# A change to a kernel

A Trainium2 kernel in raw Bass. Each change is traced through the code before it is run; then its result is given, and at the end why.

## The inputs

From the reference program:

~~~python
D_MODEL = 1024
BATCH = 1
SEQ = 1024
DEPTH = 1
DEC_BATCH = 8
DEC_SEQ = 1
PAST_LEN = 2048
PAGE_SIZE = 128
HEAD_DIM = 64
N_Q_HEADS = 8
N_KV_HEADS = 2
GQA_GROUP = N_Q_HEADS // N_KV_HEADS
WINDOW = 128
ROT_DIM = HEAD_DIM // 4
ROPE_THETA = 500000.0
N_HGRN_HEADS = 8
HGRN_DK = 64
HGRN_DV = 64
HGRN_CHUNK = 64
D_ATTN = N_Q_HEADS * HEAD_DIM
D_KV = N_KV_HEADS * HEAD_DIM
D_HGRN_K = N_HGRN_HEADS * HGRN_DK
D_HGRN = N_HGRN_HEADS * HGRN_DV
D_MIX = D_ATTN + D_HGRN
IN_SPLITS = (D_ATTN, D_KV, D_KV, D_HGRN_K, D_HGRN_K, D_HGRN, D_HGRN)
IN_COLS = sum(IN_SPLITS)
D_FF = 2816
EPS = 1e-6
NEG_INF = -1e30
kernel_name = "hymba_swa_sink_hgrn2_macaron_step"
_drawn_inputs = setup_inputs
def setup_inputs(seed: int = 0) -> dict:
    key = jax.random.key(seed)
    ks = jax.random.split(key, 24)
    f32 = jnp.float32
    def w(k, shape, fan_in):
        return jax.random.normal(k, shape, f32) * fan_in ** -0.5
    def gain(k, shape):
        return 1.0 + 0.05 * jax.random.normal(k, shape, f32)
    win_keep = min(WINDOW, PAST_LEN)
    return {
        "x_prompt": jax.random.normal(ks[0], (BATCH, SEQ, D_MODEL), f32),
        "x_sample": jax.random.normal(ks[1], (DEC_BATCH, DEC_SEQ, D_MODEL), f32),
        "cache_win_k": jax.random.normal(ks[2], (DEPTH, DEC_BATCH, win_keep, N_KV_HEADS, HEAD_DIM), f32),
        "cache_win_v": jax.random.normal(ks[3], (DEPTH, DEC_BATCH, win_keep, N_KV_HEADS, HEAD_DIM), f32),
        "state_hgrn": 0.3 * jax.random.normal(ks[4], (DEPTH, DEC_BATCH, N_HGRN_HEADS, HGRN_DK, HGRN_DV), f32),
        "ffn1_pre_g": gain(ks[5], (DEPTH, D_MODEL)),
        "ffn1_post_g": gain(ks[6], (DEPTH, D_MODEL)),
        "ffn1_w_gu": w(ks[7], (DEPTH, D_MODEL, 2 * D_FF), D_MODEL),
        "ffn1_w_down": w(ks[8], (DEPTH, D_FF, D_MODEL), D_FF),
        "mix_pre_g": gain(ks[9], (DEPTH, D_MODEL)),
        "mix_post_g": gain(ks[10], (DEPTH, D_MODEL)),
        "w_in": w(ks[11], (DEPTH, D_MODEL, IN_COLS), D_MODEL),
        "attn_sinks": 0.5 * jax.random.normal(ks[12], (DEPTH, N_Q_HEADS), f32),
        "hgrn_lb": 0.1 * jax.random.normal(ks[13], (DEPTH + 1, D_HGRN_K), f32),
        "hgrn_out_g": gain(ks[14], (DEPTH, HGRN_DV)),
        "w_out": w(ks[15], (DEPTH, D_MIX, D_MODEL), D_MIX),
        "ffn2_pre_g": gain(ks[16], (DEPTH, D_MODEL)),
        "ffn2_post_g": gain(ks[17], (DEPTH, D_MODEL)),
        "ffn2_w_gu": w(ks[18], (DEPTH, D_MODEL, 2 * D_FF), D_MODEL),
        "ffn2_w_down": w(ks[19], (DEPTH, D_FF, D_MODEL), D_FF),
    }
def setup_inputs(seed=0):
    import zlib
    import numpy as np
    out = dict(_drawn_inputs(seed))
    spreads = {}
    factors = {'attn_sinks': 8.0, 'ffn2_post_g': 3.614}
    for name, (base, spread) in spreads.items():
        noise = np.random.default_rng([zlib.crc32(name.encode()), seed]).standard_normal(out[name].shape)
        drawn = base * np.exp(spread * noise) if base else spread * noise
        out[name] = __import__('jax').numpy.asarray(drawn.astype(out[name].dtype))
    for name, factor in factors.items():
        out[name] = (out[name] * factor).astype(out[name].dtype)
    return out
~~~

## The kernel

This version passes the check below. Parts that the changes do not touch are left out, as marked.

~~~python
from contextlib import ExitStack
import numpy as np
import concourse.bass as bass
from concourse import mybir
F32 = mybir.dt.float32
F32R = mybir.dt.float32r
U32 = mybir.dt.uint32
BF16 = mybir.dt.bfloat16
ALU = mybir.AluOpType
ACT = mybir.ActivationFunctionType
AX_X = mybir.AxisListType.X
P = 128
D_MODEL, D_FF = 1024, 2816
N_PROMPT, N_SAMPLE, PAST_LEN = 1024, 8, 2048
TOK = N_PROMPT + N_SAMPLE
NG = 3
GW = TOK // NG
KT = D_MODEL // P
HT = D_FF // P
HEAD, N_HEADS, N_KV, GQA = 64, 8, 2, 4
WINDOW, ROT, THETA = 128, 16, 500000.0
EPS, NEG = 1e-6, -2.0 ** 100
CH = 128
N_CH = N_PROMPT // CH
TPH = 4
POOL_TILES = 3
IN_TILES = 22
F_MIN = 2.0 ** -32
LEVELS = (8, 16, 32, 64)
SUB = 8
FFN_STEPS = HT // 2
FFN_GRANULES, FFN_UNITS = 6, 4 * NG + NG * KT
G_IN = FFN_STEPS * FFN_GRANULES
G_OUT = G_IN + IN_TILES
OUT_TILES = NG * KT
G_FFN2 = G_OUT + OUT_TILES
U_IN = FFN_STEPS * FFN_UNITS
U_OUT = U_IN + NG * IN_TILES
U_FFN2 = U_OUT + NG * KT
UNIT_CREDIT, EVAC_CREDIT, READY_CREDIT = FFN_UNITS, NG, 3
T_K, T_V, T_Q, T_F, T_G = 0, 1, 2, 6, 18
# ... lines 42 to 44 left out
BODIES, BODY_UNITS = 8, 5
V_GAIN = {"ffn1_pre": 0, "ffn1_post": 8, "mix_pre": 16, "mix_post": 24, "ffn2_pre": 32, "ffn2_post": 40}
V_LB0, V_LB1, V_OUTG, V_SINK, V_SINKP, NV = 48, 52, 56, 57, 65, 66
M_LVL, M_SUB, NM = 0, 512, 640
# ... lines 49 to 61 left out
def build(nc, ins, outs):
    ctx = ExitStack()
    with ctx:
# ... lines 65 to 70 left out
        def put(name, shape, dt, offset=None):
            size = (2 if dt == BF16 else 4) * int(np.prod(shape[1:]))
            if offset is None:
                offset = at[0]
                at[0] += (size + 31) // 32 * 32
            assert offset + size <= end, (name, offset + size - end)
            return nc.alloc_sbuf_tensor_at(name, shape, dt, offset=offset)
# ... lines 78 to 80 left out
        ident = put("ident", [P, P], F32)
        ones = put("ones", [P, P], F32)
# ... lines 83 to 86 left out
        w_hi = [put(f"w_hi{s}", [P, 1024], F32R) for s in range(2)]
        w_lo = [put(f"w_lo{s}", [P, 1024], F32R) for s in range(2)]
        x_at = at[0]
        x_hi = put("x_hi", [P, NG, KT, GW], F32R)
        x_lo = put("x_lo", [P, NG, KT, GW], F32R)
        x_end = zone = at[0]
        y = put("y", [P, NG, KT, GW], F32)
        resid = put("resid", [P, NG, KT, GW], F32)
        h_at = at[0]
        h = put("h", [P, NG, 4, GW], F32R)
        sq_bufs = [put("sq_a", [P, KT, GW], F32), put("sq_b", [P, KT, GW], F32, h_at + 4 * GW * 4)]
# ... lines 98 to 104 left out
        rms_y = put("rms_y", [P, 2, GW], F32, silu_at + (NG + 1) * GW * 4)
        at[0] = zone
        sm = put("sm", [P, 2, GQA * 2 * CH], F32)
# ... lines 108 to 112 left out
        band_b = put("band_b", [P, 2 * CH], BF16)
        A = put("A", [P, N_HEADS, CH], F32)
# ... lines 115 to 121 stand in the diff
        state = put("state", [P, TPH, HEAD], F32)
        g_end = put("g_end", [P, TPH], F32)
        mx = put("mx", [P, 2, GQA], F32)
# ... lines 125 to 127 left out
        rden = put("rden", [P, 2, GQA], F32)
        f_s = put("f_s", [P, TPH, N_SAMPLE], F32)
        kg_s = put("kg_s", [P, TPH, N_SAMPLE], F32)
        hi_s = put("hi_s", [P, TPH, N_SAMPLE], F32)
        v_s = put("v_s", [P, N_SAMPLE], F32)
        Q = put("Q", [P, TPH, TOK], F32)
        HQ = put("HQ", [P, TPH, TOK], F32)
        fk_at = at[0]
        FK = put("FK", [P, 5, TOK], F32)
        KR = put("KR", [P, TOK], F32)
        F, KG, HI, v_raw, HG = (FK[:, 0], FK[:, 3]), (FK[:, 1], FK[:, 4]), FK[:, 2], FK[:, 4], FK[:, 0:4]
# ... lines 139 to 147 left out
        x2_hi, x2_lo = x_at + 4 * 2 * KT * GW, x_at + 4 * (NG + 2) * KT * GW
        state_s = put("state_s", [P, TPH, N_SAMPLE, HEAD], F32, x2_hi)
        k_win_s = put("k_win_s", [P, N_SAMPLE, WINDOW], F32, x2_lo)
        v_win_s = put("v_win_s", [P, N_SAMPLE, P], F32, x2_lo + 4096)
        kv_s = put("kv_s", [P, TPH, N_SAMPLE, HEAD], F32, fk_at + 4 * 4 * TOK)
        s_at = [zone + 4 * (NG + 1) * KT * GW]
        def scratch(name, shape):
            buf = put(name, shape, F32, s_at[0])
            s_at[0] += 4 * int(np.prod(shape[1:]))
# ... lines 157 to 168 stand in the diff
        raw_full = [sem(f"raw_full{s}") for s in range(3)]
# ... lines 170 to 182 stand in the diff
        resid_full = [sem(f"resid_full{g}") for g in range(NG)]
# ... lines 184 to 190 stand in the diff
        fold_no = {n: k for k, n in enumerate(n for n in norms if n[0] == "S")}
        y_fold_no = {n: k for k, n in enumerate(n for n in norms if n[0] == "F" and (n[1] == 1 or n[2] == 0))}
        GAIN_F = {0: half_gain[:, 0, :], 1: vecs[:, V_GAIN["mix_post"]:V_GAIN["mix_post"] + 8], 2: half_gain[:, 1, :]}
        block = ctx.enter_context(nc.Block())
        @block.sync
        def _(sp):
            sp.dma_start(resid[:, 0], ins["x"][0]).then_inc(resid_full[0], 16)
            sp.dma_start(vecs[:], ins["vecs"]).then_inc(S["consts_in"], 16)
# ... lines 199 to 240 left out
            def load_out(k, after=2):
                sp.wait_ge(S["w_ready"], G_OUT + k + after)
                sp.dma_start((o_raw if k % 3 == 2 and k < 2 * KT else raw[k % 3])[:], ins["w_out"][k % KT]).then_inc(raw_full[k % 3], 16)
# ... lines 244 to 250 stand in the diff
            sp.dma_start(o_raw[:], ins["w_out"][2]).then_inc(raw_full[2], 16)
            sp.wait_ge(S["st_done"], BODIES)
# ... lines 253 to 297 left out
        def _(pe):
            pe.sem_inc(S["unit_done"], UNIT_CREDIT)
# ... lines 300 to 426 left out
            def body(i):
# ... lines 428 to 479 left out
                def scores(h):
                    for j in range(2):
                        for n in range(2):
                            mm = nc.tensor.matmul(PS[:, 4 + n, j * w:(j + 1) * w], Q[half(n), 2 * h + j, c * CH:(c + 1) * CH],
# ... lines 484 to 498 stand in the diff
                    if h == 0:
# ... lines 500 to 503 left out
                    for a in range(na):
                        for n in range(2):
                            mm = nc.tensor.matmul(PS[half(n), 6, h * 2 * CH:(h + 1) * 2 * CH], v_tok[:, k0 + a, half(n)], pv[:, n, a],
# ... lines 507 to 576 left out
            def out_units(k0, k1):
                for k in range(k0, k1):
                    g = k // KT
                    pe.wait_ge(S["w_ready"], READY_CREDIT + G_OUT + k + 1)
                    if k % KT == 0:
                        pe.wait_ge(S["cat_lo_a"], g + 1)
                        pe.wait_ge(S["cat_lo_h"], g + 1)
                    if k == 0:
                        pe.wait_ge(S["unit_evac"], EVAC_CREDIT + U_OUT)
                    hi, lo = (o_hi, o_lo) if k % 3 == 2 and k < 2 * KT else (w_hi[k % 3], w_lo[k % 3])
                    unit(k % 3, U_OUT + k, [((hi[:, j * P:(j + 1) * P], lo[:, j * P:(j + 1) * P]),
                                             (x_hi[:, g, j, :], x_lo[:, g, j, :])) for j in range(KT)])
# ... lines 589 to 595 stand in the diff
                                              start=True, stop=True)
                mm.then_inc(S["s_scored"], 1)
            def sample_outputs():
                pe.wait_ge(S["qf_done"], 1)
                pe.wait_ge(S["smp_in"], 48)
                nc.tensor.matmul(PS[:, 7, 0:TPH * N_SAMPLE], head_ones[:], qk_s[:].rearrange("p t b -> p (t b)"), start=True, stop=True)
                for t in range(TPH):
                    for b in range(N_SAMPLE):
                        for o in range(2):
                            at_ = t * N_SAMPLE + b
                            mm = nc.tensor.matmul(PS[half(o), 6, at_:at_ + 1], state_s[half(o), t, b, :], qf[half(o), t, b:b + 1],
                                                  start=True, stop=True)
                mm.then_inc(S["s_o_done"], 1)
# ... lines 609 to 615 stand in the diff
                                              hv_s[0:N_SAMPLE, :].rearrange("b (t o v) -> b o t v", o=2, v=HEAD)[:, o],
                                              start=True, stop=True)
                mm.then_inc(S["kvp_done"], 1)
            def sample_attend():
                pe.wait_ge(S["pTs_done"], 1)
                pe.wait_ge(S["vrow_in"], 16)
                for b in range(N_SAMPLE):
                    for n in range(2):
                        at_ = n * N_SAMPLE + b
# ... lines 625 to 632 left out
            for j in range(TPH):
                tr = nc.tensor.transpose(PS[0:N_SAMPLE, 5, j * P:(j + 1) * P], hi_s[:, j, :], ident[:])
            tr.then_inc(S["s_turned"], 1)
            out_units(1, 2)
# ... lines 637 to 677 stand in the diff
        @block.gpsimd
        def _(pool):
            nc.gpsimd.memset(ones[:], 1.0).then_inc(S["ones_done"], 1)
# ... lines 681 to 692 left out
                def fold(g):
                    n = ("S", b + 1, g)
                    q = sq_bufs[sq_no[n]]
                    pool.wait_ge(S["sq_done"], norm_no[n] + 1)
                    nc.gpsimd.tensor_tensor(q[:, 0:KT // 2], q[:, 0:KT // 2], q[:, KT // 2:], ALU.add).then_inc(S["sq_folded"], 1)
# ... lines 698 to 738 left out
                nc.gpsimd.tensor_tensor(dd[:, 6], dd[:, 6], batch(KG[t % 2], b), ALU.mult).then_inc(S["kd_done"], 1)
# ... lines 740 to 742 left out
            for i in range(BODIES):
                body(i)
            def low_attention(g):
# ... lines 746 to 761 stand in the diff
            nc.gpsimd.tensor_tensor(state_s[:].rearrange("p t b v -> p (t b) v"), state_s[:].rearrange("p t b v -> p (t b) v"),
                                    f_s[:].rearrange("p t b -> p (t b)").unsqueeze(2).broadcast_to([P, TPH * N_SAMPLE, HEAD]),
                                    ALU.mult).then_inc(S["sdec_done"], 1)
            pool.wait_ge(S["kv_done"], 1)
# ... lines 766 to 781 stand in the diff
                    gain(o % 3, (30 if o == 2 else 41) + 2 * i + o // 3, V_GAIN["ffn2_pre"])
        @block.scalar
        def _(act):
# ... lines 785 to 809 left out
                def square_y(g):
                    act.wait_ge(S["unit_evac"], EVAC_CREDIT + y_evac[g])
                    square(("F", b, g), y[:, g])
# ... lines 813 to 818 left out
                def square_x(g):
                    square(("S", b + 1, g), resid[:, g])
# ... lines 821 to 957 left out
            def hi_attention(g):
                act.wait_ge(S["attc_done"], BODIES if g else BODIES - 1)
                nc.scalar.activation(x_hi[:, g, 0:TPH], gs(Q, g), ACT.Copy).then_inc(S["cat_hi_a"], 1)
            def hi_hgrn(g):
                act.wait_ge(S["ch_done"], g + 1)
                nc.scalar.activation(x_hi[:, g, TPH:], gs(HQ, g), ACT.Copy).then_inc(S["cat_hi_h"], 1)
            def silu_gates(g):
                nc.scalar.activation(gs(HG, g), gs(HG, g), ACT.Silu).then_inc(S["cg_done"], 1)
            def body(i):
# ... lines 967 to 972 left out
                def exponentials(h):
                    act.wait_ge(S["es_ready"], 2 * i + h + 1)
                    if i:
                        act.wait_ge(S["pt_done"], 2 * i + h - 1)
                    nc.scalar.activation(es[:, h, :], es[:, h, :], ACT.Exp).then_inc(S["es_done"], 1)
                    for q in range(GQA):
# ... lines 979 to 991 stand in the diff
                        act.wait_ge(S["att_done"], 2 * i + h)
                    nc.scalar.activation(pT[:, 0:4 * w].rearrange("p (n c) -> p n c", n=2), PS[:, 4:6, 0:2 * w],
                                         ACT.Copy).then_inc(S["ptc_done"], 1)
# ... lines 995 to 1019 left out
                nc.scalar.activation(g_end[:], gb[:, :, CH - 1], ACT.Exp).then_inc(S["gend_done"], 1)
                exponentials(0)
# ... lines 1022 to 1028 stand in the diff
                    head_log(0, 2, TPH, 6)
                    head_exp(0, 2)
                act.wait_ge(S["kdt_done"], i + 1)
                nc.scalar.activation(kdT[:], PS[:, 7, :], ACT.Copy).then_inc(S["kdtc_done"], 1)
# ... lines 1033 to 1050 stand in the diff
                act.wait_ge(S["o_done"], i + 1)
                nc.scalar.activation(batch(HQ[:, t], b), PS[:, 7, :].rearrange("p (j c) -> p j c", j=TPH),
                                     ACT.Copy).then_inc(S["oc_done"], 1)
# ... lines 1054 to 1059 left out
            ST = slice(N_PROMPT, TOK)
            def out_split(k):
                dst, src = (o_hi, o_raw) if k % 3 == 2 and k < 2 * KT else (w_hi[k % 3], raw[k % 3])
                use = (33, 33, 22)[k % 3] + k // 3
                act.wait_ge(raw_full[k % 3], 16 * use + 16)
                act.wait_ge(S["unit_done"], UNIT_CREDIT + U_OUT + k - 2)
                nc.scalar.activation(dst[:], src[:], ACT.Copy).then_inc(S["w_hi_done"], 1)
# ... lines 1067 to 1078 stand in the diff
            out_split(2)
            head_squares(1)
            act.wait_ge(S["s_turned"], 1)
# ... lines 1082 to 1085 left out
            hi_attention(1)
            act.wait_ge(S["css_done"], 3)
# ... lines 1088 to 1095 stand in the diff
            head_squares(2)
            act.wait_ge(S["s_max"], 1)
            nc.scalar.activation(st_s[0:64, 3:4], st_s[0:64, 3:4], ACT.Exp).then_inc(S["s_exp"], 1)
# ... lines 1099 to 1106 left out
            nc.scalar.activation(pT_s[:], PS[:, 3, 0:64], ACT.Copy).then_inc(S["pTs_done"], 1)
            out_split(10)
# ... lines 1109 to 1148 stand in the diff
        @block.vector
        def _(dve):
            seq = Seq(dve, S["dve_seq"])
            dve.sem_inc(S["unit_evac"], EVAC_CREDIT)
            dve.sem_inc(S["w_ready"], READY_CREDIT)
# ... lines 1154 to 1158 left out
            def split_lo(n, s):
                dve.wait_ge(S["w_hi_done"], n + 1)
                nc.vector.tensor_tensor(w_lo[s][:], raw[s][:], w_hi[s][:].bitcast(F32), ALU.subtract)\
                    .then_inc(S["w_ready"], 1)
            def fold(n):
                q = sq_bufs[sq_no[n]]
                dve.wait_ge(S["sq_done"], norm_no[n] + 1)
                nc.vector.tensor_tensor(q[:, 0:KT // 2], q[:, 0:KT // 2], q[:, KT // 2:], ALU.add).then_inc(S["y_folded"], 1)
# ... lines 1167 to 1169 left out
                nc.vector.tensor_tensor(y[:, g], y[:, g], rb, ALU.mult).then_inc(S["y_scaled"], 1)
# ... lines 1171 to 1207 left out
                            nc.vector.tensor_tensor(silu_g[:, g], PS[:, v % 3, :GW], rms[:, g], ALU.mult).then_inc(S["unit_evac"], 1)
# ... lines 1209 to 1211 left out
                            nc.vector.tensor_tensor(prod[:, g], PS[:, v % 3, :GW], rms[:, g], ALU.mult).then_inc(S["unit_evac"], 1)
# ... lines 1213 to 1258 left out
                        nc.vector.tensor_tensor(y[:, g, m, :], y[:, g, m, :], PS[:, d % 3, :GW], ALU.add).then_inc(S["unit_evac"], 1)
# ... lines 1260 to 1384 left out
            def head_scaled(g):
                dve.wait_ge(S["crms_done"], g + 1)
                nc.vector.tensor_tensor(gs(HQ, g), gs(HQ, g), c_root[:], ALU.mult).then_inc(S["co_done"], 1)
            def head_gated(g):
                dve.wait_ge(S["co_done"], g + 1)
                dve.wait_ge(S["cg_done"], g + 1)
                nc.vector.scalar_tensor_tensor(gs(HQ, g), gs(HQ, g), vecs[:, V_OUTG:V_OUTG + 1], gs(HG, g),
                                               ALU.mult, ALU.mult).then_inc(S["ch_done"], 1)
            def low_hgrn(g):
                dve.wait_ge(S["cat_hi_h"], g + 1)
                nc.vector.tensor_tensor(x_lo[:, g, TPH:], gs(HQ, g), x_hi[:, g, TPH:].bitcast(F32),
                                        ALU.subtract).then_inc(S["cat_lo_h"], 1)
            def body(i):
# ... lines 1398 to 1440 left out
                def sub_max(h):
# ... lines 1442 to 1446 left out
                    seq(nc.vector.scalar_tensor_tensor(per(mx), per(mx), HEAD ** -0.5, sinks, ALU.mult, ALU.max))
                    seq(nc.vector.tensor_scalar(nm[:, h, :], mx[:, h, :], -1.0, None, ALU.mult))
                    nc.vector.tensor_tensor(per(es), sinks, per(mx), ALU.subtract).then_inc(S["es_ready"], 1)
# ... lines 1450 to 1456 stand in the diff
                    if i:
                        dve.wait_ge(S["o_done"], i)
                    dve.wait_ge(S["gend_done"], i + 1)
# ... lines 1460 to 1502 left out
                over(1)
# ... lines 1504 to 1514 stand in the diff
                    level(i + 1, 2)
# ... lines 1516 to 1520 left out
            ST = slice(N_PROMPT, TOK)
            def out_split(k):
                hi, lo, src = (o_hi, o_lo, o_raw) if k % 3 == 2 and k < 2 * KT else (w_hi[k % 3], w_lo[k % 3], raw[k % 3])
                dve.wait_ge(S["w_hi_done"], G_OUT + k + 1)
                nc.vector.tensor_tensor(lo[:], src[:], hi[:].bitcast(F32), ALU.subtract).then_inc(S["w_ready"], 1)
            def out_evac(k):
                dve.wait_ge(S["unit_done"], UNIT_CREDIT + U_OUT + k + 1)
                nc.vector.tensor_copy(y[:, k // KT, k % KT, :], PS[:, k % 3, :GW]).then_inc(S["unit_evac"], 1)
            def scaled(g):
                dve.wait_ge(S["rms_done"], norm_no[("F", 1, g)] + 1)
                rb = rms_y[:, g % 2, :].unsqueeze(1).broadcast_to([P, KT, GW])
                nc.vector.tensor_tensor(y[:, g], y[:, g], rb, ALU.mult).then_inc(S["y_scaled"], 1)
            def added(g):
                dve.wait_ge(S["y_scaled"], NG + g + 1)
                dve.wait_ge(resid_full[g], 32)
                for m in range(KT):
                    st = nc.vector.scalar_tensor_tensor(resid[:, g, m, :], y[:, g, m, :], GAIN_F[1][:, m:m + 1],
# ... lines 1538 to 1547 stand in the diff
            nc.vector.tensor_tensor(qk_s[:], HQ[:, :, ST], kg_s[:], ALU.mult).then_inc(S["qf_done"], 1)
            dve.wait_ge(S["att_done"], 2 * BODIES)
            dve.wait_ge(S["win_out"], 32)
            nc.vector.tensor_copy(pick[0:N_SAMPLE], ident[0:N_SAMPLE, 0:N_SAMPLE].unsqueeze(2).broadcast_to([N_SAMPLE, N_SAMPLE, HEAD]))\
# ... lines 1552 to 1643 stand in the diff
    s, t = np.arange(CH)[:, None], np.arange(CH)[None]
    mixc = np.zeros((P, NM), np.float32)
    for i, b in enumerate(LEVELS):
# ... lines 1647 to 1666 left out
def kernel(**inputs):
# ... lines 1668 to 1671 left out
    arrays = {"x": c(x.reshape(NG, GW, KT, P).transpose(0, 3, 2, 1))}
# ... lines 1673 to 1683 left out
    q, k, v, hq, hf, hi, hg = np.split(w_in, np.cumsum([512, 128, 128, 512, 512, 512])[:6], axis=1)
# ... lines 1685 to 1687 left out
    arrays["w_in"] = c(w_in.reshape(KT, P, IN_TILES, P).transpose(2, 1, 0, 3)).reshape(IN_TILES, P, KT * P)
    w_out = inputs["w_out"][0]
    w_att = w_out[:512].reshape(N_KV, GQA, HEAD, D_MODEL).transpose(1, 0, 2, 3).reshape(512, D_MODEL)
# ... lines 1691 to 1697 stand in the diff
    arrays.update(tables())
    nc = bacc.Bacc("TRN2", target_bir_lowering=False, num_devices=1)
    ins = {k: nc.dram_tensor("in_" + k, v.shape, F32, kind="ExternalInput").ap() for k, v in arrays.items()}
# ... lines 1701 to 1711 left out
    sp = r["out_state"].reshape(2, HEAD, TPH, HEAD).transpose(2, 0, 1, 3).reshape(1, 1, N_HEADS, HEAD, HEAD)
# ... lines 1713 to 1717 left out
~~~

## The check

Each version is built for the chip and then run in the instruction-level simulator with its race detector on. The run must end, and the outputs must be finite and agree with the reference within bounds. A version can fail by a data race, a semaphore race, a deadlock, NaN or inf, wrong values, a read of memory that it has not written, or a refusal by the build. The simulator fills memory that was never written with NaN and refuses most reads of bytes that still belong to an earlier tile.

## Change 1, to the kernel above

~~~diff
--- before.py
+++ after.py
@@ -115,7 +115,6 @@
         v_at = at[0]
         V = put("V", [P, N_CH, P], F32)
         kdT = put("kdT", [P, TPH * CH], F32)
-        diag = put("diag", [P, GQA, CH], F32)
         v_tok = put("v_tok", [P, N_CH, P], F32)
         St = put("St", [P, 2 * TPH, HEAD], F32)
         state_at = at[0]
@@ -157,12 +156,12 @@
             assert s_at[0] <= state_at
             return buf
         hv_s = scratch("hv_s", [P, N_HEADS * HEAD])
-        pick = scratch("pick", [P, N_SAMPLE, HEAD])
         v_row = scratch("v_row", [P, P])
         sT = scratch("sT", [P, 2 * N_SAMPLE * GQA])
         pT_s = scratch("pT_s", [P, 2 * N_SAMPLE * GQA])
         p_s = scratch("p_s", [P, WINDOW])
         st_s = scratch("st_s", [P, 6])
+        pick = put("pick", [P, N_SAMPLE, HEAD], F32, zone + 4 * KT * GW)
         qf = put("qf", [P, TPH, N_SAMPLE], F32, x2_hi + 8192)
         qk_s = put("qk_s", [P, TPH, N_SAMPLE], F32, x2_hi + 8192 + 128)
         PS = ctx.enter_context(nc.psum_tensor("PS", [P, 8, 512], F32))
@@ -170,13 +169,13 @@
         for n in ("consts_in w_gained w_hi_done w_ready unit_done unit_evac x_split_lo x_split_hi x_new y_scaled "
                   "sq_done ss_done sq_folded y_folded root_done rms_done spilled gain_done ones_done y_zero silu_done "
                   "h_ready mixc_in rope_in smp_in out_in win_out sig_done fmax_done ln_done rot_done rot_read roped vtp_done "
-                  "vtok_done scan_done vt_done vc_done gend_done a_done kd_done diag_done "
+                  "vtok_done scan_done vt_done vc_done gend_done a_done kd_done divided "
                   "band_done dif0 dif1 dif2 dif3 dif4 dif5 dec0 dec1 dec2 dec3 dec4 dec5 dec6 dec7 qk0 qk1 qk2 qk3 qk4 qk7 "
                   "lvl0 lvl1 lvl2 lvl3 lvl4 "
                   "kdt_done kdtc_done o_done oc_done s_done st_done mem_zero sc_done es_ready es_done "
                   "exp_done rd_done pt_done ptc_done att_done attc_done csq_done css_done croot_done "
                   "crms_done co_done cg_done ch_done cat_hi_a cat_hi_h cat_lo_a cat_lo_h x_split_lo_late "
-                  "s_turned vrow_done hv_done vrow_in qf_done pick_done kcol_done s_scored s_o_done sT_done hqs_done sT_turned s_max s_exp "
+                  "s_turned vrow_done hv_done vrow_in qf_done pick_done kcol_done y2_sq y2_folded y2_scaled x2_half x2_hi x2_low s_scored s_o_done sT_done hqs_done sT_turned s_max s_exp "
                   "s_prob sP_turned pTs_done s_att_done s_attc_done kvp_done kv_done sdec_done snew_done half_in "
                   "h_hi_done h_lo_done dve_seq cleared").split():
             sem(n)
@@ -184,7 +183,7 @@
         S = sems
         norms = [("S", 0, g) for g in range(NG)]
         norms += [("F", 0, g) for g in range(NG)] + [("S", 1, g) for g in range(NG)]
-        norms += [("F", 1, 0), ("F", 1, 1), ("S", 2, 0), ("S", 2, 1), ("F", 1, 2), ("S", 2, 2)]
+        norms += [("F", 1, 0), ("S", 2, 0), ("F", 1, 1), ("S", 2, 1), ("F", 1, 2), ("S", 2, 2)]
         norms += [("F", 2, g) for g in range(NG)]
         norm_no = {n: i for i, n in enumerate(norms)}
         sq_no = {n: 1 if n in (("F", 0, 2), ("S", 0, 1), ("S", 1, 1), ("S", 2, 0), ("S", 2, 1), ("S", 2, 2), ("F", 2, 2)) else 0 for n in norms}
@@ -244,7 +243,7 @@
             load_out(3, 1)
             sp.wait_ge(S["unit_done"], UNIT_CREDIT + U_OUT)
             sp.dma_start(state_s[:], ins["state"]).then_inc(S["smp_in"], 16)
-            sp.dma_start(k_win_s[:, :, 0:WINDOW - 1], ins["k_cache"]).then_inc(S["smp_in"], 16)
+            sp.dma_start(k_win_s[:], ins["k_cache"]).then_inc(S["smp_in"], 16)
             sp.dma_start(v_win_s[0:WINDOW - 1], ins["v_cache"]).then_inc(S["smp_in"], 16)
             load_out(4, 1)
             sp.wait_ge(S["o_done"], BODIES)
@@ -484,15 +483,14 @@
                                                   KR[half(n), k0 * CH:(c + 1) * CH], start=False, stop=True, skip_group_check=True)
                     mm.then_inc(S["sc_done"], 1)
                 def probs_by_key(h):
-                    pe.wait_ge(S["diag_done"], 2 * i + h + 1)
+                    pe.wait_ge(S["divided"], 2 * i + h + 1)
                     pe.wait_ge(S["exp_done"], 2 * i + 2)
                     if h:
                         pe.wait_ge(S["ptc_done"], 2 * i + 1)
                     for q in range(GQA):
                         for a in range(na):
                             at_ = (q % 2) * w + a * CH
-                            mm = nc.tensor.matmul(PS[:, 4 + q // 2, at_:at_ + CH], sm[:, h, q * w + a * CH:q * w + (a + 1) * CH],
-                                                  diag[:, q, :], start=True, stop=True)
+                            mm = nc.tensor.transpose(PS[:, 4 + q // 2, at_:at_ + CH], sm[:, h, q * w + a * CH:q * w + (a + 1) * CH], ident[:])
                     mm.then_inc(S["pt_done"], 1)
                 def attend(h):
                     pe.wait_ge(S["ptc_done"], 2 * i + h + 1)
@@ -589,7 +587,6 @@
             half = lambda o: slice(HEAD * o, HEAD * (o + 1))
             def sample_scores():
                 pe.wait_ge(S["kcol_done"], 1)
-                pe.wait_ge(S["croot_done"], 3)
                 for b in range(N_SAMPLE):
                     for n in range(2):
                         mm = nc.tensor.matmul(PS[:, 4 + n, b * GQA:(b + 1) * GQA], k_win_s[half(n), b, :], Q[half(n), :, N_PROMPT + b],
@@ -609,7 +606,6 @@
             def sample_values():
                 pe.wait_ge(S["hv_done"], 1)
                 pe.wait_ge(S["pick_done"], 1)
-                pe.wait_ge(S["croot_done"], 4)
                 for b in range(N_SAMPLE):
                     for o in range(2):
                         mm = nc.tensor.matmul(PS[half(o), 4 + b // 2, 256 * (b % 2):256 * (b % 2) + 256], pick[0:N_SAMPLE, b, :],
@@ -637,41 +633,70 @@
             pe.wait_ge(S["vrow_done"], 1)
             pe.wait_ge(S["hv_done"], 1)
             head_sums(1, 0, TPH, 4)
-            out_units(2, 5)
+            out_units(2, 3)
+            pe.wait_ge(S["croot_done"], 3)
+            sample_values()
+            out_units(3, 4)
+            pe.wait_ge(S["kv_done"], 1)
+            sample_outputs()
             sample_scores()
-            sample_outputs()
-            out_units(5, 6)
+            out_units(4, 5)
             pe.wait_ge(S["sT_done"], 1)
             nc.tensor.transpose(PS[0:W, 4, 0:WINDOW], sT[:], ident[:])\
                 .then_inc(S["sT_turned"], 1)
-            out_units(6, 7)
+            out_units(5, 6)
             pe.wait_ge(S["hqs_done"], 1)
             pe.wait_ge(S["s_exp"], 2)
             head_sums(2, 0, TPH, 4)
-            out_units(7, 8)
+            out_units(6, 7)
             pe.wait_ge(S["s_prob"], 1)
             nc.tensor.transpose(PS[:, 3, 0:W], p_s[0:W, :], ident[0:W, 0:W]).then_inc(S["sP_turned"], 1)
-            out_units(8, 9)
+            out_units(7, 8)
             sample_attend()
-            sample_values()
-            out_units(9, 14)
-            pe.wait_ge(S["kv_done"], 1)
+            out_units(8, 12)
+            pe.wait_ge(S["s_attc_done"], 1)
             norm_sum(("F", 1, 0))
-            out_units(14, 18)
+            out_units(12, 17)
+            norm_sum(("S", 2, 0))
+            out_units(17, 18)
             norm_sum(("F", 1, 1))
-            out_units(18, 20)
-            norm_sum(("S", 2, 0))
-            out_units(20, OUT_TILES)
+            out_units(18, 23)
             norm_sum(("S", 2, 1))
-            def x_ready(g):
-                pe.wait_ge(S["x_split_lo"], NG * 2 + g + 1)
-                pe.wait_ge(S["x_split_lo_late"], NG * 2 + g + 1)
-            def by_then(g):
+            out_units(23, OUT_TILES)
+            def last_sum(part):
+                i = norm_no[("F", 1, 2)]
+                pe.wait_ge(S["y2_folded"], part + 1)
+                if part == 0:
+                    pe.wait_ge(S["root_done"], i - 1)
+                for m in range(2):
+                    mm = nc.tensor.matmul(PS[:, 3 + i % 2, :GW], ones[:], sq_bufs[sq_no[("F", 1, 2)]][:, KT // 2 * part + m, :],
+                                          start=(part == 0 and m == 0), stop=(part == 1 and m == 1))
+                if part:
+                    mm.then_inc(S["ss_done"], 1)
+            def pair_unit(g, o, halves=False):
                 if g == 0:
-                    norm_sum(("F", 1, 2))
-                elif g == 2:
-                    norm_sum(("S", 2, 2))
-            pair_by_group(G_FFN2, U_FFN2, x_ready, by_then)
+                    pe.wait_ge(S["w_ready"], READY_CREDIT + G_FFN2 + o + 1)
+                bank = (2 * g + o) % 3
+                pe.wait_ge(S["unit_evac"], U_FFN2 + 2 * g + o + 1)
+                for k in range(KT):
+                    if halves and k % (KT // 2) == 0:
+                        pe.wait_ge(S["x2_low"], 2 * k // KT + 1)
+                    wh, wl, vh, vl = w_hi[o][:, k * P:(k + 1) * P], w_lo[o][:, k * P:(k + 1) * P], x_hi[:, g, k, :], x_lo[:, g, k, :]
+                    nc.tensor.matmul(PS[:, bank, :GW], wh, vh, start=(k == 0), stop=False)
+                    nc.tensor.matmul(PS[:, bank, :GW], wh, vl, start=False, stop=False)
+                    mm = nc.tensor.matmul(PS[:, bank, :GW], wl, vh, start=False, stop=(k == KT - 1))
+                mm.then_inc(S["unit_done"], 1)
+            last_sum(0)
+            pe.wait_ge(S["x_split_lo_late"], NG * 2 + 1)
+            pair_unit(0, 0)
+            last_sum(1)
+            pair_unit(0, 1)
+            pe.wait_ge(S["x_split_lo_late"], NG * 2 + 2)
+            pair_unit(1, 0)
+            pair_unit(1, 1)
+            pair_unit(2, 0, halves=True)
+            norm_sum(("S", 2, 2))
+            pair_unit(2, 1)
             ffn(G_FFN2, U_FFN2, 1, 2)
             for g in range(1, NG):
                 norm_sum(("F", 2, g))
@@ -746,16 +771,6 @@
                 pool.wait_ge(S["cat_hi_a"], g + 1)
                 nc.gpsimd.tensor_tensor(x_lo[:, g, 0:TPH], Q[:, :, g * GW:(g + 1) * GW],
                                         x_hi[:, g, 0:TPH].bitcast(F32), ALU.subtract).then_inc(S["cat_lo_a"], 1)
-            def border_low(g):
-                pool.wait_ge(S["x_split_hi"], NG * 2 + g + 1)
-                t = slice(0, POOL_TILES)
-                nc.gpsimd.tensor_tensor(x_lo[:, g, t], resid[:, g, t], x_hi[:, g, t].bitcast(F32), ALU.subtract)\
-                    .then_inc(S["x_split_lo"], 1)
-            def border_fold(g):
-                n = ("S", 2, g)
-                q = sq_bufs[sq_no[n]]
-                pool.wait_ge(S["sq_done"], norm_no[n] + 1)
-                nc.gpsimd.tensor_tensor(q[:, 0:KT // 2], q[:, 0:KT // 2], q[:, KT // 2:], ALU.add).then_inc(S["sq_folded"], 1)
             low_attention(0)
             low_attention(1)
             pool.wait_ge(S["s_o_done"], 1)
@@ -766,16 +781,11 @@
             pool.wait_ge(S["sdec_done"], 1)
             nc.gpsimd.tensor_tensor(state_s[:], state_s[:], kv_s[:], ALU.add).then_inc(S["snew_done"], 1)
             low_attention(2)
-            border_low(0)
-            border_fold(0)
             gain(0, 41, V_GAIN["ffn2_pre"])
-            border_low(1)
             gain(1, 41, V_GAIN["ffn2_pre"])
-            border_fold(1)
             gain(2, 30, V_GAIN["ffn2_pre"])
             gain(0, 42, V_GAIN["ffn2_pre"])
-            border_low(2)
-            border_fold(2)
+            pool.wait_ge(S["x_new"], 2 * NG)
             nc.gpsimd.memset(y[:], 0.0).then_inc(S["y_zero"], 1)
             with pool.Fori(1, FFN_STEPS) as i:
                 for o in range(4):
@@ -979,13 +989,12 @@
                         last = nc.scalar.activation(sm[:, h, q * w:(q + 1) * w], PS[:, 4 + q // 2, (q % 2) * w:(q % 2 + 1) * w], ACT.Exp,
                                                     bias=nm[:, h, q:q + 1], scale=HEAD ** -0.5, accum_out=rsum[:, h, q:q + 1])
                     last.then_inc(S["exp_done"], 1)
-                def reciprocals(h):
+                def divide(h):
                     act.wait_ge(S["rd_done"], 2 * i + h + 1)
-                    if 2 * i + h:
-                        act.wait_ge(S["pt_done"], 2 * i + h)
                     for q in range(GQA):
-                        last = nc.scalar.activation(diag[:, q, :], ident[:], ACT.Copy, scale=rden[:, h, q:q + 1])
-                    last.then_inc(S["diag_done"], 1)
+                        part = sm[:, h, q * w:(q + 1) * w]
+                        last = nc.scalar.activation(part, part, ACT.Copy, scale=rden[:, h, q:q + 1])
+                    last.then_inc(S["divided"], 1)
                 def probs(h):
                     act.wait_ge(S["pt_done"], 2 * i + h + 1)
                     if 2 * i + h:
@@ -1022,7 +1031,7 @@
                 unit_end(0)
                 if b and t < TPH - 1:
                     logs(t + 1)
-                reciprocals(0)
+                divide(0)
                 unit_end(1)
                 if i == BODIES - 1:
                     act.wait_ge(S["css_done"], 2)
@@ -1033,18 +1042,19 @@
                 exponentials(1)
                 unit_end(2)
                 if i == BODIES - 1:
-                    act.wait_ge(S["unit_done"], UNIT_CREDIT + U_OUT - 2)
-                    hi_attention(0)
+                    act.wait_ge(S["unit_evac"], EVAC_CREDIT + U_OUT - 2)
+                    silu_gates(0)
                 probs(0)
                 if i < BODIES - 1:
                     first_decays(i + 1)
-                reciprocals(1)
+                divide(1)
                 if i < BODIES - 1:
                     decay(i + 1, 1)
+                if i == BODIES - 1:
+                    hi_attention(0)
                 unit_end(3)
                 if i == BODIES - 1:
-                    act.wait_ge(S["unit_evac"], EVAC_CREDIT + U_OUT)
-                    silu_gates(0)
+                    hi_hgrn(0)
                 probs(1)
                 if i < BODIES - 1:
                     decay(i + 1, 2)
@@ -1067,12 +1077,19 @@
             def square_y(g):
                 act.wait_ge(S["unit_evac"], EVAC_CREDIT + U_OUT + KT * (g + 1))
                 square(("F", 1, g), y[:, g])
+            half_of = lambda a: slice(KT // 2 * a, KT // 2 * (a + 1))
+            def square_last(a):
+                n = ("F", 1, 2)
+                act.wait_ge(S["unit_evac"], EVAC_CREDIT + U_OUT + 2 * KT + KT // 2 * (a + 1))
+                act.wait_ge(S["ss_done"], norm_no[("F", 1, 1)] + 1)
+                nc.scalar.activation(sq_bufs[sq_no[n]][:, half_of(a)], y[:, 2, half_of(a)], ACT.Square, scale=D_MODEL ** -0.5)\
+                    .then_inc(S["sq_done" if a else "y2_sq"], 1)
             def border_hi(g):
                 act.wait_ge(S["x_new"], NG + g + 1)
                 nc.scalar.activation(x_hi[:, g], resid[:, g], ACT.Copy).then_inc(S["x_split_hi"], 1)
             def square_x(g):
                 square(("S", 2, g), resid[:, g])
-            hi_hgrn(0)
+            act.wait_ge(S["unit_evac"], EVAC_CREDIT + U_OUT)
             silu_gates(1)
             silu_gates(2)
             act.preload_act_table_set("natural_log_exp_and_others")
@@ -1088,8 +1105,8 @@
             head_log(1, 0, TPH, 4)
             head_exp(1, 3)
             out_split(4)
+            out_split(5)
             hi_hgrn(1)
-            out_split(5)
             out_split(6)
             out_split(7)
             act.wait_ge(S["hqs_done"], 1)
@@ -1109,40 +1126,46 @@
             act.wait_ge(S["s_att_done"], 1)
             nc.scalar.activation(Q[:, :, ST], PS[:, 3, 0:TPH * N_SAMPLE].rearrange("p (t b) -> p t b", t=TPH),
                                  ACT.Copy).then_inc(S["s_attc_done"], 1)
-            out_split(11)
-            out_split(12)
             act.wait_ge(S["out_in"], 64)
             act.wait_ge(S["s_attc_done"], 1)
             hi_attention(2)
-            out_split(13)
+            out_split(11)
             hi_hgrn(2)
-            out_split(14)
+            out_split(12)
             act.wait_ge(S["cat_lo_h"], NG)
             square_y(0)
+            out_split(13)
+            out_split(14)
+            inverse(("F", 1, 0))
             out_split(15)
             out_split(16)
-            inverse(("F", 1, 0))
+            border_hi(0)
             out_split(17)
+            square_x(0)
             out_split(18)
             square_y(1)
             out_split(19)
-            border_hi(0)
+            inverse(("S", 2, 0))
             out_split(20)
-            square_x(0)
             inverse(("F", 1, 1))
             out_split(21)
+            square_last(0)
             out_split(22)
-            inverse(("S", 2, 0))
+            border_hi(1)
             out_split(23)
-            border_hi(1)
+            square_x(1)
             split_hi(0, 67, 41, U_OUT + 22)
-            square_x(1)
             split_hi(1, 68, 41, U_OUT + 23)
-            square_y(2)
             inverse(("S", 2, 1))
+            square_last(1)
             split_hi(2, 69, 30, U_OUT + 24)
             inverse(("F", 1, 2))
-            border_hi(2)
+            for a in range(2):
+                if a:
+                    act.wait_ge(S["x_new"], 2 * NG)
+                else:
+                    act.wait_ge(S["x2_half"], 1)
+                nc.scalar.activation(x_hi[:, 2, half_of(a)], resid[:, 2, half_of(a)], ACT.Copy).then_inc(S["x2_hi"], 1)
             square_x(2)
             inverse(("S", 2, 2))
             ffn(U_FFN2, 1, [41, 41, 30], 66, 2, lambda: None)
@@ -1450,7 +1473,7 @@
                 def over(h):
                     dve.wait_ge(S["exp_done"], 2 * i + h + 1)
                     if i:
-                        dve.wait_ge(S["diag_done"], 2 * i + h - 1)
+                        dve.wait_ge(S["divided"], 2 * i + h - 1)
                     seq(nc.vector.tensor_tensor(rsum[:, h, :], rsum[:, h, :], es[:, h, :], ALU.add))
                     nc.vector.reciprocal(rden[:, h, :], rsum[:, h, :]).then_inc(S["rd_done"], 1)
                 def states():
@@ -1504,11 +1527,11 @@
                 weights_low(2)
                 if not after:
                     head_scaled(0)
+                    head_gated(0)
                 unit_end(3)
                 states()
                 if not after:
                     weights_low(3)
-                    head_gated(0)
                     return
                 if after:
                     decayed(i + 1, 0)
@@ -1538,10 +1561,38 @@
                                                         resid[:, g, m, :], ALU.mult, ALU.add)
                 st.then_inc(S["x_new"], 1)
             def border_low(g):
-                t = slice(POOL_TILES, KT)
                 dve.wait_ge(S["x_split_hi"], NG * 2 + g + 1)
-                nc.vector.tensor_tensor(x_lo[:, g, t], resid[:, g, t], x_hi[:, g, t].bitcast(F32), ALU.subtract)\
+                nc.vector.tensor_tensor(x_lo[:, g], resid[:, g], x_hi[:, g].bitcast(F32), ALU.subtract)\
                     .then_inc(S["x_split_lo_late"], 1)
+            def border_fold(g):
+                n = ("S", 2, g)
+                q = sq_bufs[sq_no[n]]
+                dve.wait_ge(S["sq_done"], norm_no[n] + 1)
+                nc.vector.tensor_tensor(q[:, 0:KT // 2], q[:, 0:KT // 2], q[:, KT // 2:], ALU.add).then_inc(S["sq_folded"], 1)
+            half_of = lambda a: slice(KT // 2 * a, KT // 2 * (a + 1))
+            def last_fold(a):
+                q = sq_bufs[sq_no[("F", 1, 2)]]
+                if a:
+                    dve.wait_ge(S["sq_done"], norm_no[("F", 1, 2)] + 1)
+                else:
+                    dve.wait_ge(S["y2_sq"], 1)
+                lo, hi = KT // 2 * a, KT // 2 * a + 2
+                nc.vector.tensor_tensor(q[:, lo:hi], q[:, lo:hi], q[:, hi:hi + 2], ALU.add).then_inc(S["y2_folded"], 1)
+            def last_new(a):
+                t = half_of(a)
+                dve.wait_ge(S["rms_done"], norm_no[("F", 1, 2)] + 1)
+                rb = rms_y[:, 0, :].unsqueeze(1).broadcast_to([P, KT // 2, GW])
+                nc.vector.tensor_tensor(y[:, 2, t], y[:, 2, t], rb, ALU.mult).then_inc(S["y2_scaled"], 1)
+                dve.wait_ge(S["y2_scaled"], a + 1)
+                dve.wait_ge(resid_full[2], 32)
+                for m in range(t.start, t.stop):
+                    st = nc.vector.scalar_tensor_tensor(resid[:, 2, m, :], y[:, 2, m, :], GAIN_F[1][:, m:m + 1],
+                                                        resid[:, 2, m, :], ALU.mult, ALU.add)
+                st.then_inc(S["x_new" if a else "x2_half"], 1)
+            def last_low(a):
+                t = half_of(a)
+                dve.wait_ge(S["x2_hi"], a + 1)
+                nc.vector.tensor_tensor(x_lo[:, 2, t], resid[:, 2, t], x_hi[:, 2, t].bitcast(F32), ALU.subtract).then_inc(S["x2_low"], 1)
             low_hgrn(0)
             out_split(2)
             nc.vector.tensor_tensor(qf[:], HQ[:, :, ST], f_s[:], ALU.mult)
@@ -1552,92 +1603,103 @@
                 .then_inc(S["pick_done"], 1)
             out_evac(0)
             out_split(3)
-            head_scaled(1)
             out_evac(1)
             out_split(4)
+            head_scaled(1)
+            out_evac(2)
+            dve.wait_ge(S["smp_in"], 48)
+            nc.vector.tensor_copy(k_win_s[:, :, WINDOW - 1], KR[:, ST]).then_inc(S["kcol_done"], 1)
+            out_split(5)
             head_gated(1)
-            out_evac(2)
-            out_split(5)
-            low_hgrn(1)
+            dve.wait_ge(S["kvp_done"], 1)
+            dve.wait_ge(S["kcol_done"], 1)
+            for t in range(TPH):
+                src = PS[:, 4:8, :].rearrange("p a (b t v) -> p t (a b) v", b=2, t=TPH)[:, t]
+                kvp = nc.vector.tensor_tensor(kv_s[:, t], src, kg_s[:, t, :].unsqueeze(2).broadcast_to([P, N_SAMPLE, HEAD]), ALU.mult)
+            kvp.then_inc(S["kv_done"], 1)
             out_evac(3)
             out_split(6)
-            dve.wait_ge(S["smp_in"], 48)
-            nc.vector.tensor_copy(k_win_s[:, :, WINDOW - 1], KR[:, ST]).then_inc(S["kcol_done"], 1)
-            out_evac(4)
-            out_split(7)
+            low_hgrn(1)
+            dve.wait_ge(S["s_o_done"], 1)
+            small = lambda bank: PS[:, bank, 0:TPH * N_SAMPLE].rearrange("p (t b) -> p t b", t=TPH)
+            seq(nc.vector.tensor_tensor(qk_s[:], hi_s[:], small(7), ALU.mult))
+            nc.vector.tensor_tensor(HQ[:, :, ST], qk_s[:], small(6), ALU.add).then_inc(S["hqs_done"], 1)
             dve.wait_ge(S["s_scored"], 1)
             for n in range(2):
                 turn = nc.vector.tensor_copy(sT[:, 32 * n:32 * n + 32], PS[:, 4 + n, 0:32])
             turn.then_inc(S["sT_done"], 1)
-            dve.wait_ge(S["s_o_done"], 1)
-            small = lambda bank: PS[:, bank, 0:TPH * N_SAMPLE].rearrange("p (t b) -> p t b", t=TPH)
-            seq(nc.vector.tensor_tensor(qk_s[:], hi_s[:], small(7), ALU.mult))
-            nc.vector.tensor_tensor(HQ[:, :, ST], qk_s[:], small(6), ALU.add).then_inc(S["hqs_done"], 1)
-            out_evac(5)
+            out_evac(4)
+            out_split(7)
             dve.wait_ge(S["sT_turned"], 1)
             sink = vecs[0:64, V_SINKP:V_SINKP + 1]
             seq(nc.vector.tensor_reduce(st_s[0:64, 0:1], PS[0:64, 4, 0:WINDOW], AX_X, ALU.max))
             seq(nc.vector.scalar_tensor_tensor(st_s[0:64, 1:2], st_s[0:64, 0:1], HEAD ** -0.5, sink, ALU.mult, ALU.max))
             seq(nc.vector.tensor_scalar(st_s[0:64, 2:3], st_s[0:64, 1:2], -1.0, None, ALU.mult))
             nc.vector.tensor_tensor(st_s[0:64, 3:4], sink, st_s[0:64, 1:2], ALU.subtract).then_inc(S["s_max"], 1)
+            out_evac(5)
             out_split(8)
-            out_evac(6)
             dve.wait_ge(S["s_exp"], 2)
             seq(nc.vector.tensor_tensor(st_s[0:64, 4:5], st_s[0:64, 4:5], st_s[0:64, 3:4], ALU.add))
             seq(nc.vector.reciprocal(st_s[0:64, 5:6], st_s[0:64, 4:5]))
             nc.vector.tensor_scalar(p_s[0:64], p_s[0:64], st_s[0:64, 5:6], None, ALU.mult).then_inc(S["s_prob"], 1)
+            out_evac(6)
             out_split(9)
+            head_scaled(2)
             out_evac(7)
-            head_scaled(2)
             out_split(10)
+            head_gated(2)
             out_evac(8)
-            head_gated(2)
             out_split(11)
-            dve.wait_ge(S["kvp_done"], 1)
-            for t in range(TPH):
-                src = PS[:, 4:8, :].rearrange("p a (b t v) -> p t (a b) v", b=2, t=TPH)[:, t]
-                kvp = nc.vector.tensor_tensor(kv_s[:, t], src, kg_s[:, t, :].unsqueeze(2).broadcast_to([P, N_SAMPLE, HEAD]), ALU.mult)
-            kvp.then_inc(S["kv_done"], 1)
             out_evac(9)
+            low_hgrn(2)
             out_split(12)
             out_evac(10)
             out_split(13)
+            fold(("F", 1, 0))
             out_evac(11)
             out_split(14)
-            low_hgrn(2)
             out_evac(12)
+            scaled(0)
             out_split(15)
-            fold(("F", 1, 0))
             out_evac(13)
+            added(0)
             out_split(16)
             out_evac(14)
             out_split(17)
-            scaled(0)
+            border_low(0)
             out_evac(15)
             out_split(18)
-            added(0)
+            border_fold(0)
             out_evac(16)
             out_split(19)
             fold(("F", 1, 1))
             out_evac(17)
             out_split(20)
-            border_low(0)
             out_evac(18)
+            scaled(1)
             out_split(21)
-            scaled(1)
             out_evac(19)
+            added(1)
             out_split(22)
-            added(1)
             out_evac(20)
+            last_fold(0)
             out_split(23)
             out_evac(21)
             border_low(1)
+            split_lo(G_FFN2, 0)
             out_evac(22)
-            split_lo(G_FFN2, 0)
+            border_fold(1)
+            split_lo(G_FFN2 + 1, 1)
             out_evac(23)
-            split_lo(G_FFN2 + 1, 1)
-            fold(("F", 1, 2))
-            ffn(G_FFN2, U_FFN2, 1, 2, lambda: None, {(0, 1): lambda: scaled(2), (1, 0): lambda: added(2), (1, 1): lambda: border_low(2)})
+            last_fold(1)
+            def last_halves():
+                last_new(0)
+                last_new(1)
+            def last_lows():
+                last_low(0)
+                last_low(1)
+                border_fold(2)
+            ffn(G_FFN2, U_FFN2, 1, 2, lambda: None, {(0, 0): last_halves, (0, 1): last_lows})
 def tables():
     ident = np.eye(P, dtype=np.float32)
     head_ones = np.kron(np.eye(2), np.ones((HEAD, HEAD))).astype(np.float32)
@@ -1691,7 +1753,8 @@
     w_out = np.concatenate([w_att, w_out[512:]], axis=0)
     arrays["w_out"] = c(w_out.reshape(KT, P, KT, P).transpose(2, 1, 0, 3)).reshape(KT, P, KT * P)
     kc, vc = inputs["cache_win_k"][0], inputs["cache_win_v"][0]
-    arrays["k_cache"] = c(kc[:, 1:].reshape(N_SAMPLE, WINDOW - 1, P).transpose(2, 0, 1))
+    arrays["k_cache"] = np.zeros((P, N_SAMPLE, WINDOW), np.float32)
+    arrays["k_cache"][:, :, :WINDOW - 1] = kc[:, 1:].reshape(N_SAMPLE, WINDOW - 1, P).transpose(2, 0, 1)
     arrays["v_cache"] = c(vc[:, 1:].reshape(N_SAMPLE, WINDOW - 1, P).transpose(1, 0, 2))
     arrays["state"] = c(inputs["state_hgrn"][0].reshape(N_SAMPLE, TPH, 2, HEAD, HEAD)
                         .transpose(2, 3, 1, 0, 4)).reshape(P, TPH, N_SAMPLE, HEAD)
~~~

### Trace

1. The hunks, in the diff's order.
- SBUF: `diag` (2048 bytes) goes, so every buffer after it that is placed without an offset drops by 2048. `pick` leaves scratch for `zone + 4 * KT * GW`, inside `y[:, 1]`.
- Semaphores: `diag_done` becomes `divided`. Added are `y2_sq y2_folded y2_scaled x2_half x2_hi x2_low`.
- `norms`: pass 1 becomes F10, S20, F11, S21, F12, S22.
- SP: all of `k_win_s` is loaded. The host pads `k_cache` with a zero column.
- PE: `probs_by_key` transposes `sm` with `ident`. The sample steps move, two croot waits go and one comes in. `last_sum` and `pair_unit` replace `pair_by_group`.
- Pool: `border_low` and `border_fold` go, and the memset of `y` waits for `x_new`.
- ACT: `divide` scales `sm` in place. Gate, HGRN and border work moves, and group 2 is squared and split in halves.
- DVE: order changes, with new `border_fold`, `last_fold`, `last_new`, `last_low`. The `fold` and `scaled` calls for group 2 go, and so does its `added`.

2. Is in-place division ordered? ACT writes `sm` by exp and increments `exp_done`. DVE `over` waits for that and then increments `rd_done`; `divide` waits `rd_done >= 2i+h+1`. PE waits `divided >= 2i+h+1`: 1 for body 0 h=0, 8 for body 3 h=1, 16 for body 7 h=1. `over` rewrites `rden` only after `divided >= 2i+h-1`, which covers the previous body's same h. The transpose takes F32 from SBUF and writes F32 PSUM, which is legal. Closed.

3. Does `pick` meet live bytes? It has 8*64*4 = 2048 bytes at zone+11008, and `y[:, 1, 0]` starts there. `out_evac(8)` writes that tile, but DVE waits `kvp_done` before `out_evac(3)`, so PE has read `pick` by then. What it overlays from the bodies depends on left-out sizes; the write follows `att_done >= 16`. An overlap with `A` cannot be settled from the print.

4. Scratch: `state_at` falls 2048 and scratch shrinks by `pick`'s 2048, so `assert s_at[0] <= state_at` keeps its margin. SP's reload of `resid[:, 1]` over scratch is in left-out lines, so its gate against the new order is not visible.

5. PSUM banks 4 to 7: `sample_values` writes all four. It follows `croot_done >= 3`, so `head_log(1, 0, TPH, 4)` has read them. DVE reads them for `kv_done`, which PE waits for before `sample_outputs` (6, 7) and `sample_scores` (4, 5). `sT_done` guards the transpose into bank 4, and `hqs_done` with `s_exp >= 2` guards `head_sums(2, ...)`. The next writer is `norm_sum` of F10, number 9, bank 4, behind `s_attc_done`. ACT, a strict FIFO queue by the Trainium skill's TensorE page, issues that copy late. The head log for group 2 is in left-out lines.

6. `kv_s` covers 8192 bytes from `FK[:, 4]`, reaching into `KR`. The sample columns of `KR` begin at 4128+4096 = 8224, past its end, and DVE also waits `kcol_done`. The window DMA was waited by `win_out >= 32`. Clear.

7. Does the output loop lock? `out_split(5)` on ACT needs unit 2, which PE runs before `sample_values`. `hi_hgrn(1)` needs `head_gated(1)`, which DVE issues after its own split 5; ACT's split 5 now stands before `hi_hgrn(1)`. `kv_done` comes before DVE's `out_evac(3)`, and PE needs it only after unit 3. No cycle here.

8. Norm counters in pass 1. Numbers: F10 9, S20 10, F11 11, S21 12, F12 13, S22 14. ACT's squares raise `sq_done` for 9 to 14 in that order, with `square_last` raising `sq_done` only for a=1, so `sq_done` stays exact. `last_sum(0)` waits `root_done >= 12`, so F11's bank 4 is read. `ss_done` is raised once for F12. `sq_folded` gets three increments from DVE in place of Pool's three. These agree.

9. Group 2 halves: `last_fold` leaves sums in planes 0, 1 and 4, 5; `last_sum` reads `KT // 2 * part + m`, the same planes. `pair_unit(2, 0, halves=True)` waits `x2_low` 1 at k=0 and 2 at k=4. `pair_unit(g, o)` waits `unit_evac >= U_FFN2 + 2g + o + 1`; with credit 3 that is the evacuation of the unit three earlier. Sound.

10. Which shared counters lost an increment? `fold(("F", 1, 2))` raised `y_folded`; `last_fold` raises only `y2_folded`. `y_fold_no` is an unchanged line: every F norm with `n[1] == 1 or n[2] == 0`, giving F00 0, F10 1, F11 2, F12 3, F20 4. F12 still takes index 3. So the count before the FFN2 post-norm is now 3 rather than 4, and F20's own fold brings it to 4. Its index asks for 4+1 = 5, and no other increment is printed. The wait itself is in a left-out line, but the dictionary exists to give such a threshold.

11. `y_scaled` has the same shape. `scaled(2)` raised it; `last_new` raises `y2_scaled` instead. Pass 0 gives 3, pass 1 now gives 2 (groups 0 and 1), so pass 2 starts from 5, not 6. `added(g)` waits `NG + g + 1`, the cumulative form for pass 1; the same form in pass 2 asks for 7, 8, 9. After the first pass-2 scale the count is 6. That waiting line is left out too, but an exact cumulative wait would stop there.

12. Other lost increments: `x_new` still reaches 6 through `last_new(1)`, which Pool's `x_new >= 2 * NG` needs. `x_split_hi` lacks group 2, but the printed waiters in this pass are for groups 0 and 1. `x_split_lo` has lost its printed waiter, `x_ready`.

13. Weighing: the printed reorderings hold up by their semaphores, with a small unseen risk in the SP reloads and the `pick` overlay. The two counters shared across passes each come up one short after the mixer, and nothing in the diff adjusts `y_fold_no` or restores the increment. The likely first failure is in the last post-norm: PE waiting `y_folded` 5 with 4 available, so the run would stop there. `y_scaled` would be the second such stop.

Verdict before the run: it deadlocks (chance of passing: 14 in 100).

### Result

The version deadlocked.

~~~text
DeadlockException: Deadlock detected!
simulate(): machine quiescent with 10 timeline(s) still parked — deadlock:
  The program has branches, so an instruction said to be still to come may never run.
  Core 0: PE is stuck at I-7177 (EventSemaphore, just before kernel.py:338): y_folded (Sem116) is 4 and must be >= 5. Everything found on this core that adds to it has run; DVE I-10852 (TensorTensor, kernel.py:1189) is the last in program order.
  Core 0: DVE is stuck at I-10862 (TensorTensor, kernel.py:1282): unit_done (Sem107) is 914 and must be >= 915. PE I-7189 (Matmult, kernel.py:306) would add 1, but comes 11 instructions after I-7177, where PE is stuck; 3 more instructions would add to it.
  Core 0: PL is stuck at I-10919 (EventSemaphore): barrier_Pool_Activation_PE_DVE_SP_gather (Sem96) is 0 and must be >= 4. SP I-10916 (Drain, just after kernel.py:207) would add 1, but comes 5 instructions after I-428, where SP is stuck; 3 more instructions would add to it.
  Core 0: ACT is stuck at I-8648 (EventSemaphore, just before kernel.py:813): ss_done (Sem114) is 15 and must be >= 16. PE I-7181 (Matmult, kernel.py:338) would add 1, but comes 4 instructions after I-
~~~

## Trying a fix

Step 10 found this fault: PE at I-7177 holds `y_folded` at 4 against 5, because `last_fold` raises only `y2_folded`. Step 11's `y_scaled` has the same slip in `last_new`. Restoring each missing increment on the second half keeps left-out thresholds valid.

~~~diff
--- before.py
+++ after.py
@@ -666,5 +666,8 @@
             def last_sum(part):
                 i = norm_no[("F", 1, 2)]
-                pe.wait_ge(S["y2_folded"], part + 1)
+                if part:
+                    pe.wait_ge(S["y_folded"], y_fold_no[("F", 1, 2)] + 1)
+                else:
+                    pe.wait_ge(S["y2_folded"], 1)
                 if part == 0:
                     pe.wait_ge(S["root_done"], i - 1)
@@ -1578,11 +1581,14 @@
                     dve.wait_ge(S["y2_sq"], 1)
                 lo, hi = KT // 2 * a, KT // 2 * a + 2
-                nc.vector.tensor_tensor(q[:, lo:hi], q[:, lo:hi], q[:, hi:hi + 2], ALU.add).then_inc(S["y2_folded"], 1)
+                nc.vector.tensor_tensor(q[:, lo:hi], q[:, lo:hi], q[:, hi:hi + 2], ALU.add).then_inc(S["y_folded" if a else "y2_folded"], 1)
             def last_new(a):
                 t = half_of(a)
                 dve.wait_ge(S["rms_done"], norm_no[("F", 1, 2)] + 1)
                 rb = rms_y[:, 0, :].unsqueeze(1).broadcast_to([P, KT // 2, GW])
-                nc.vector.tensor_tensor(y[:, 2, t], y[:, 2, t], rb, ALU.mult).then_inc(S["y2_scaled"], 1)
-                dve.wait_ge(S["y2_scaled"], a + 1)
+                nc.vector.tensor_tensor(y[:, 2, t], y[:, 2, t], rb, ALU.mult).then_inc(S["y_scaled" if a else "y2_scaled"], 1)
+                if a:
+                    dve.wait_ge(S["y_scaled"], 2 * NG)
+                else:
+                    dve.wait_ge(S["y2_scaled"], 1)
                 dve.wait_ge(resid_full[2], 32)
                 for m in range(t.start, t.stop):
~~~

`y_folded` reaches 4 with the last half-fold and 5 with F20's fold; `y_scaled` enters the last pass at 6. Each split wait asks for what DVE has raised by then, and data order is unchanged. No buffer moves. The remaining risk is a fault hidden behind the deadlock, in the final norm or in left-out waits on `x_split_hi` or `x_split_lo`. Passing is the likelier outcome. Chance of passing: 77 in 100.

The patched version passed the check.

The pass confirms the cure: both old counts are whole again and no fault hid behind the deadlock in the simulator; the patched version was not run on a chip. Nothing of the change is given up and no order is added, since each changed wait is still met by the increment of the same DVE instruction as before, and the earlier increments that it counts come from DVE instructions ahead of that one. The `y_scaled` half rests on waits in left-out lines and was not tested alone. Dropping F12 from `y_fold_no` would be another place to mend `y_folded`.

## Why change 1 failed

A cumulative threshold must not exceed the increments that can be issued before it. The rule follows from the code: no increment remained, so a chip would hang as well, and the Trainium skill's page on debugging hangs names unsatisfiable waits as a cause. Before the change, `fold(("F", 1, 2))` and `scaled(2)` supplied the missing increments.

The trace in hindsight. Step 10 decided it, with the right counts, though on a left-out wait; the message bears it out. Step 11, also on left-out waits, counted 5 before pass 2 correctly. The run stopped before reaching that point, and the patched version restores the sixth increment, so no run shows that stop. Step 3's overlay and step 4's reload gate rested on left-out lines; the patched version keeps the same placement and passed, which settles the simulator's view only.

To carry over. When a change moves one group's step from a cumulative semaphore to a new one, recount the old semaphore to the last pass and compare it with every later threshold, including numbering dictionaries built from the norm list.
